# A change to a kernel

A Trainium2 kernel in Tile for eight cores. Each change is traced through the code before it is run; then its result is given, and at the end why.

## The inputs

From the reference program:

~~~python
D_MODEL = 1024
BATCH = 1
SEQ = 256
DEPTH = 2
CHUNK = 64
Q_BLOCK = 128
HEAD_DIM = 64
A_Q_HEADS = D_MODEL // (2 * HEAD_DIM)
A_KV_HEADS = A_Q_HEADS // 4
WINDOW = 128
WINDOW_CHUNKS = WINDOW // CHUNK
B_HEADS = D_MODEL // (2 * HEAD_DIM)
C_HEADS = D_MODEL // HEAD_DIM
MEM_LEN = 256
MEM_HEADS = 4
MEM_HEAD_DIM = D_MODEL // MEM_HEADS
D_FF = 256 * ((8 * D_MODEL // 3 + 255) // 256)
N_EXPERTS = 8
TOP_K = 2
D_EXPERT = 7 * D_MODEL // 2
N_EVEN = (DEPTH + 1) // 2
N_ODD = DEPTH // 2
ALPHA = (2.0 * DEPTH) ** 0.25
BETA = (8.0 * DEPTH) ** -0.25
LN_EPS = 1e-5
FORGET_BIAS_INIT = 3.0
AB_SPLITS = (A_Q_HEADS * HEAD_DIM, A_KV_HEADS * HEAD_DIM, A_KV_HEADS * HEAD_DIM,
             B_HEADS * HEAD_DIM, B_HEADS * HEAD_DIM, B_HEADS * HEAD_DIM)
AB_IN = sum(AB_SPLITS)
AB_OUT = (A_Q_HEADS + B_HEADS) * HEAD_DIM
C_SPLITS = (C_HEADS * HEAD_DIM, C_HEADS * HEAD_DIM, C_HEADS * HEAD_DIM, C_HEADS)
C_IN = sum(C_SPLITS)
C_OUT = C_HEADS * HEAD_DIM
def setup_float32(seed: int = 0) -> dict:
    key = jax.random.key(0)
    ks = jax.random.split(key, 20)
    def nrm(k, shape, scale):
        return jax.random.normal(k, shape, jnp.float32) * scale
    d_inv = D_MODEL ** -0.5
    return {
        "x": nrm(ks[0], (BATCH, SEQ, D_MODEL), 1.0),
        "mem": nrm(ks[1], (BATCH, MEM_LEN, D_MODEL), 1.0),
        "ln_g": 1.0 + nrm(ks[2], (DEPTH, 3, D_MODEL), 0.02),
        "ln_b": nrm(ks[3], (DEPTH, 3, D_MODEL), 0.02),
        "mem_wq": nrm(ks[4], (DEPTH, D_MODEL, D_MODEL), d_inv),
        "mem_wkv": nrm(ks[5], (DEPTH, D_MODEL, 2 * D_MODEL), d_inv),
        "mem_wo": nrm(ks[6], (DEPTH, D_MODEL, D_MODEL), d_inv * BETA),
        "ab_w_in": nrm(ks[7], (N_EVEN, D_MODEL, AB_IN), d_inv),
        "ab_sinks": nrm(ks[8], (N_EVEN, A_Q_HEADS), 1.0),
        "ab_w_out": nrm(ks[9], (N_EVEN, AB_OUT, D_MODEL), AB_OUT ** -0.5 * BETA),
        "c_w_in": nrm(ks[10], (N_ODD, D_MODEL, C_IN), d_inv),
        "c_b_f": FORGET_BIAS_INIT + nrm(ks[11], (N_ODD, C_HEADS), 0.1),
        "c_w_out": nrm(ks[12], (N_ODD, C_OUT, D_MODEL), C_OUT ** -0.5 * BETA),
        "ffn_w_gate": nrm(ks[13], (N_EVEN, D_MODEL, D_FF), d_inv),
        "ffn_w_up": nrm(ks[14], (N_EVEN, D_MODEL, D_FF), d_inv),
        "ffn_w_down": nrm(ks[15], (N_EVEN, D_FF, D_MODEL), D_FF ** -0.5 * BETA),
        "moe_router": nrm(ks[16], (N_ODD, D_MODEL, N_EXPERTS), d_inv),
        "moe_w_gate": nrm(ks[17], (N_ODD, N_EXPERTS, D_MODEL, D_EXPERT), d_inv),
        "moe_w_up": nrm(ks[18], (N_ODD, N_EXPERTS, D_MODEL, D_EXPERT), d_inv),
        "moe_w_down": nrm(ks[19], (N_ODD, N_EXPERTS, D_EXPERT, D_MODEL), D_EXPERT ** -0.5 * BETA),
    }
def setup_float32(seed=0):
    import zlib
    import numpy as np
    out = dict(_drawn_inputs(seed))
    spreads = {}
    factors = {'ab_sinks': 7.991, 'c_b_f': 44.04}
    for name, (base, spread) in spreads.items():
        noise = np.random.default_rng([zlib.crc32(name.encode()), seed]).standard_normal(out[name].shape)
        drawn = base * np.exp(spread * noise) if base else spread * noise
        out[name] = __import__('jax').numpy.asarray(drawn.astype(out[name].dtype))
    for name, factor in factors.items():
        out[name] = (out[name] * factor).astype(out[name].dtype)
    return out
def setup_inputs():
    return {k: jnp.asarray(v).astype(jnp.bfloat16) for k, v in setup_float32(0).items()}
~~~

## The kernel

This version passes the check below. Parts that the changes do not touch are left out, as marked.

~~~python
from contextlib import ExitStack
import numpy as np
import concourse.bass as bass
from concourse import mybir
ALL8 = ("core_a", "core_b", "hbm")
G8 = [list(range(8))]
BF = mybir.dt.bfloat16
F32 = mybir.dt.float32
I32 = mybir.dt.int32
U32 = mybir.dt.uint32
ACT = mybir.ActivationFunctionType
ALU = mybir.AluOpType
AX = mybir.AxisListType
ALPHA = 4.0 ** 0.25
EPS = 1e-5
NEG = -1.0e30
def input_shard_spec():
    return {
        "mem_wo": (None, None, ALL8),
        "ab_w_out": (None, None, ALL8),
        "c_w_out": (None, None, ALL8),
        "ffn_w_gate": (None, None, ALL8),
        "ffn_w_up": (None, None, ALL8),
        "ffn_w_down": (None, ALL8, None),
        "moe_w_gate": (None, ALL8, None, None),
        "moe_w_up": (None, ALL8, None, None),
        "moe_w_down": (None, ALL8, None, None),
    }
def _np_bf16(a):
    import ml_dtypes
    return np.ascontiguousarray(a.astype(ml_dtypes.bfloat16))
def _const_tables():
# ... lines 33 to 39 left out
    bias = np.full((8, 128, 384), NEG)
    for h in range(8):
        slope = 2.0 ** (-(h + 1.0))
        for q in range(256):
            c, qi = divmod(q, 64)
            for kc in (c - 1, c):
# ... lines 46 to 49 left out
                v = -slope * np.abs(qi + 64 - kj)
                off = 0 if q < 128 else 128
                bias[h, q % 128, off + k] = v
    return _np_bf16(cst), _np_bf16(bias)
O_SM, O_CM, O_NT, O_RT, O_IO = 0, 128, 256, 384, 512
N_CST = 768
NSEM = 19
def kernel(tc, ins, outs):
    nc = tc.nc
    out = outs[0]
# ... lines 60 to 62 left out
    bias_d = nc.inline_tensor(bias_np, name="k_bias")
    e8_d = nc.inline_tensor(np.broadcast_to(np.arange(8, dtype=np.float32)[None, :], (32, 8)).copy(), name="k_e8")
    pid_s = nc.sync.partition_id()
    pid_v = nc.vector.partition_id()
    pid_t = nc.tensor.partition_id()
    V, S, P, T = nc.vector, nc.scalar, nc.gpsimd, nc.tensor
    def bc(ap, shape):
        return ap.to_broadcast(shape)
    es = ExitStack()
    cp = es.enter_context(tc.sbuf_pool(name="cp", bufs=1))
    wk = es.enter_context(tc.sbuf_pool(name="wk", bufs=1))
    pp = es.enter_context(tc.psum_pool(name="pp", bufs=8))
    def bank(dt=F32, name="pb"):
        return pp.tile([128, 512 if dt == F32 else 1024], dt, name=name, tag="bank")
    EXPLN, SILU = "natural_log_exp_and_others", "silu_and_others"
    ET = mybir.EngineType
    es.enter_context(tc.manual_schedule(engines={ET.PE, ET.Activation, ET.DVE, ET.SP}))
    nc.scalar.preload_act_table_set(EXPLN)
    ident_t = cp.tile([128, 128], BF, name="ident")
    ident = ident_t[:]
    cst = cp.tile([128, N_CST], BF, name="cst")
    abias = cp.tile([128, 384], BF, name="abias")
    ones = cp.tile([128, 128], BF, name="ones")
    nones = cp.tile([128, 128], BF, name="nones")
    lnones = cp.tile([128, 128], BF, name="lnones")
    zeros = cp.tile([128, 512], BF, name="zeros")
    of32 = cp.tile([33, 128], F32, name="of32")
    gb = cp.tile([128, 96], F32, name="gb")
    X = [cp.tile([128, 2048], BF, name="xb%d" % i) for i in range(4)]
    M = [cp.tile([128, 8, 32], BF, name="mx%d" % i) for i in range(2)]
    cmbg = cp.tile([128, 2, 8], BF, name="cmbg")
    pd = cp.tile([128, 2, 8, 4, 32], BF, name="pd")
    def v_h(x):
        return x[:].rearrange("p (r c t) -> p r c t", r=8, c=8)
    def v_o(x):
        return x[:].rearrange("p (r f) -> p r f", r=8)
    def v_rs(x, hf):
        return x[:, hf * 1024:hf * 1024 + 1024].rearrange("p (r c t) -> p r c t", r=8, c=4)
    def v_row(x):
        return x[:].rearrange("p (a d) -> p a d", a=2)
    ar = es.enter_context(tc.sbuf_pool(name="ar", bufs=1))
    def at(kb, shape, name):
        return ar.tile(shape, BF, name=name, offset=int(kb * 1024))
# ... lines 106 to 111 left out
    wq = [at(28, [128, 8, 256], "wq0"), at(96, [128, 8, 256], "wq1")]
    wo = [at(32, [128, 4, 2, 128], "wo0"), at(100, [128, 4, 2, 128], "wo1")]
    KT = [at(144 + i, [128, 2, 256], "KT%d" % i) for i in range(2)]
    VM = [at(146 + i, [128, 2, 256], "VM%d" % i) for i in range(2)]
# ... lines 116 to 119 left out
    cw = [at(89 + 2 * i, [128, 8, 128], "cw%d" % i) for i in range(3)]
    cwf = at(95, [128, 8, 64], "cwf")
# ... lines 122 to 125 left out
    W = ins["ab_w_in"][0].rearrange("(k p) n -> p k n", p=128)
    for i, (b, sh) in enumerate(((0, 1), (768, 1), (512, 4), (1280, 1), (640, 4), (1792, 1))):
# ... lines 128 to 131 left out
    sk = cp.tile([128, 1], BF, name="sk")
    ld(out=sk[:], in_=ins["ab_sinks"][0:1, bass.ds(pid_s, 1)].to_broadcast([128, 1]))
    lnr = cp.tile([96, 128], BF, name="lnr")
# ... lines 135 to 137 left out
    bulk = []
    def add(out_, in_):
        bulk.append(lambda: ld(out=out_, in_=in_))
    def add_kv(l):
        kv = ins["mem_wkv"][l].rearrange("(k p) n -> p k n", p=128)
        add(wkv[l][0][:], kv[:, :, bass.ds(hq * 256, 256)])
        add(wkv[l][1][:], kv[:, :, bass.ds(hq * 256 + 1024, 256)])
    def add_qo(l):
        add(wq[l][:], ins["mem_wq"][l].rearrange("(k p) n -> p k n", p=128)[:, :, bass.ds(hq * 256, 256)])
        add(wo[l][:], ins["mem_wo"][l].rearrange("(h p j) n -> p h j n", h=4, j=2))
    for i in range(2):
        add(mrow[i][:], ins["mem"][0, i * 128:(i + 1) * 128])
    add_kv(0)
    W0 = ins["ab_w_out"][0]
    add(wout[0][0:64], W0[0:512].rearrange("(r p) n -> p r n", p=64))
    add(wout[0][64:128], W0[512:1024].rearrange("(r p) n -> p r n", p=64))
    add_qo(0)
    add(fg[:], ins["ffn_w_gate"][0].rearrange("(k p) n -> p k n", p=128))
    add(fu[:], ins["ffn_w_up"][0].rearrange("(k p) n -> p k n", p=128))
    n_w0 = len(bulk)
    Wd = ins["ffn_w_down"][0]
    add(fd[:, 0:2], Wd[0:256].rearrange("(k p) n -> p k n", p=128))
    add(fd[0:96, 2], Wd[256:352])
    add_kv(1)
    NB = 7
# ... lines 163 to 179 left out
    cwf2 = cp.tile([128, 8, 2], BF, name="cwf2")
    bfr = cp.tile([33, 1], BF, name="bfr")
    rtb = cp.tile([128, 8, 8], BF, name="rtb")
    e8 = cp.tile([32, 8], F32, name="e8")
    def add_l1():
        W = ins["c_w_in"][0].rearrange("(k p) n -> p k n", p=128)
        add(cwf2[:], W[:, :, bass.ds(pid_s * 2 + 3072, 2)])
        for i in range(3):
            add(cw[i][:], W[:, :, bass.ds(pid_s * 128 + 1024 * i, 128)])
        add(bfr[0:1, :], ins["c_b_f"][0:1, bass.ds(pid_s * 2, 1)])
        add(bfr[32:33, :], ins["c_b_f"][0:1, bass.ds(pid_s * 2 + 1, 1)])
        add(wout[1][:], ins["c_w_out"][0].rearrange("(r p) n -> p r n", p=128))
        add_qo(1)
        add(rtb[:], ins["moe_router"][0].rearrange("(k p) e -> p k e", p=128))
        add(e8[:], e8_d[:, :])
# ... lines 195 to 198 left out
    def pump(n, gate=None):
        for _ in range(min(n, len(bulk))):
            d = bulk.pop(0)()
            if gate is not None:
                tc.add_manual_dep(d.ins, gate.ins.name, mybir.DependencyInfo(mybir.DependencyClass.Sync, mybir.DependencyReason.DATA), reason="pace")
# ... lines 204 to 210 left out
    skf = cp.tile([128, 1], F32, name="skf")
    pump(n_w0)
    xall = [t[:] for t in X] + [t[:] for t in M] + [cmbg[:]]
    coll = tc.collective(replica_groups=G8, sems=NSEM, shared_outs=xall)
    cc = coll.__enter__()
    sems = list(cc.sems)
    def exch(dst, src, **pat):
        s = sems.pop(0)
        inc = cc.remote_dma_broadcast_einops(dst, src, remote_sem=s, **pat)
        cc.wait_inc(s, inc, acquire=[dst])
    def a2a(dst, src):
        exch(dst[:], src[:], rearrange="R p S t -> S p R t")
    def gather_h(x, hb):
        exch(v_h(x), hb[:], repeat="R p c t -> S p R c t")
    def gather_o(x, o):
        exch(v_o(x), o[:], repeat="R p f -> S p R f")
    def redscat(x, hf):
        exch(v_rs(x, hf), pd[:, hf], rearrange="R p S c t -> S p R c t")
    for j in range(2):
        ps = bank(BF, "pxT")
        for k in range(8):
            T.transpose(ps[:, k * 128:(k + 1) * 128], xrow[j][:, k * 128:(k + 1) * 128], ident)
        pv_ = ps[:].rearrange("p (k t) -> p k t", k=8)
        V.tensor_copy(xT[:, 0:5, j * 128:(j + 1) * 128], pv_[:, 0:5])
        S.copy(xT[:, 5:8, j * 128:(j + 1) * 128], pv_[:, 5:8])
    def g_of(i, l):
        o = (i * 3 + l) * 8
        return gb[:, o:o + 8]
    def b_of(i, l):
        o = 48 + (i * 3 + l) * 8
        return gb[:, o:o + 8]
    def layer_norm(hres, mix, i, l, want_f32=True, fill_pe=None, table=None):
        sh = [128, 8, 32]
        r = wk.tile(sh, F32, name="ln_r", tag="k1", bufs=6)
        V.scalar_tensor_tensor(r[:], hres[:], ALPHA, mix, ALU.mult, ALU.add)
        rr = wk.tile([128, 8, 64], BF, name="ln_rr", tag="k1", bufs=6)
        V.tensor_copy(rr[:, :, 0:32], r[:])
        S.square(rr[:, :, 32:64], r[:])
        pst = bank(name="pst")
        for c in range(8):
            T.matmul(pst[:, 0:64], lnones[:], rr[:, c, :], start=(c == 0), stop=(c == 7))
        fp_ = fill_pe[0]() if fill_pe else None
        m2 = wk.tile([128, 32], F32, name="ln_m2")
        S.square(m2[:], pst[:, 0:32])
        y = wk.tile(sh, F32, name="ln_y", tag="k1", bufs=6)
        V.tensor_sub(y[:], r[:], bc(pst[:, 0:32].unsqueeze(1), sh))
        var = wk.tile([128, 32], F32, name="ln_var")
        V.tensor_sub(var[:], pst[:, 32:64], m2[:])
        V.tensor_scalar(var[:], var[:], 0.0, EPS, ALU.max, ALU.add)
        V.tensor_mul(y[:], y[:], bc(g_of(i, l).unsqueeze(2), sh))
        S.activation(var[:], var[:], ACT.Ln)
        rstd = wk.tile([128, 32], F32, name="ln_rstd")
        S.activation(rstd[:], var[:], ACT.Exp, scale=-0.5)
        if table:
            nc.scalar.preload_act_table_set(table)
        V.tensor_mul(y[:], y[:], bc(rstd[:].unsqueeze(1), sh))
        hb = wk.tile(sh, BF, name="hb", tag="k1", bufs=6)
        gate = V.tensor_add(hb[:], y[:], bc(b_of(i, l).unsqueeze(2), sh))
        h = None
        if want_f32:
            h = wk.tile(sh, F32, name="hres", bufs=2)
            V.tensor_add(h[:], y[:], bc(b_of(i, l).unsqueeze(2), sh))
        if fill_pe:
            fill_pe[1](fp_)
        return h, hb, gate
    def col_proj(w_of, rhs_of, mx, npump, filler=None):
        ps = bank(name="pproj")
        for r in range(8):
            T.matmul(ps[:, 0:256], w_of(r), rhs_of(r), start=(r == 0), stop=(r == 7))
        mo = wk.tile([128, 8, 32], BF, name="mo", tag="h", bufs=8)
        g = V.tensor_copy(mo[:].rearrange("p s t -> p (s t)"), ps[:, 0:256])
        a2a(mx, mo)
        pump(npump, g)
        if filler is not None:
            filler()
        return mx[:]
    def mem_t():
        for i in range(2):
            ps = bank(BF, "pmT")
            for k in range(8):
                T.transpose(ps[:, k * 128:(k + 1) * 128], mrow[i][:, k * 128:(k + 1) * 128], ident)
            pv_ = ps[:].rearrange("p (k t) -> p k t", k=8)
            V.tensor_copy(mT[:, 0:5, i * 128:(i + 1) * 128], pv_[:, 0:5])
            S.copy(mT[:, 5:8, i * 128:(i + 1) * 128], pv_[:, 5:8])
    def mem_k(l):
        ps = bank(name="pmk")
        for jc in range(2):
            for k in range(8):
                T.matmul(ps[:, jc * 256:jc * 256 + 256], wkv[l][0][:, k, jc * 128:jc * 128 + 128], mT[:, k, :], start=(k == 0), stop=(k == 7))
        return ps
    def mem_k_out(l, ps):
        S.mul(KT[l][:].rearrange("p j m -> p (j m)"), ps[:], 1.0 / 16.0)
    def mem_v(l):
        ps = bank(name="pmv")
        for mi in range(2):
            for k in range(8):
                T.matmul(ps[:, mi * 256:mi * 256 + 256], mT[:, k, mi * 128:mi * 128 + 128], wkv[l][1][:, k, :], start=(k == 0), stop=(k == 7))
        return ps
    def mem_v_out(l, ps):
        V.tensor_copy(VM[l][:].rearrange("p j m -> p (j m)"), ps[:])
    pgu = []
    s4 = (pid_t % 2) * 4
    def mem_attn(hb, gate, l, xh, xo, mx, np1, np2, np3):
        gather_h(xh, hb)
        pump(np1, gate)
        hv = v_h(xh)
        pq = bank(name="pmq")
        for jc in range(2):
            for k in range(8):
                T.matmul(pq[:, jc * 128:jc * 128 + 128], wq[l][:, k, jc * 128:jc * 128 + 128], hv[:, bass.ds(s4, 4), k, :], start=(k == 0), stop=(k == 7))
        qm = wk.tile([128, 256], BF, name="ma_q", tag="h", bufs=8)
        V.tensor_copy(qm[:], pq[:, 0:256])
        ps = bank(name="pms")
        for jc in range(2):
            T.matmul(ps[:, 0:256], qm[:, jc * 128:jc * 128 + 128], KT[l][:, jc, :], start=(jc == 0), stop=(jc == 1))
        nm = wk.tile([128, 1], F32, name="ma_nm")
        V.tensor_reduce(nm[:], ps[:, 0:256], AX.X, ALU.max, negate=True)
        p = wk.tile([128, 256], BF, name="ma_p", tag="h", bufs=8)
        sm = wk.tile([128, 1], F32, name="ma_s")
        S.activation(p[:], ps[:, 0:256], ACT.Exp, bias=nm[:, 0:1], accum_out=sm[:])
        V.reciprocal(sm[:], sm[:])
        V.tensor_scalar_mul(p[:], p[:], sm[:, 0:1])
        pt = bank(BF, "pmaT")
        for i in range(2):
            T.transpose(pt[:, i * 128:(i + 1) * 128], p[:, i * 128:(i + 1) * 128], ident)
        pT = wk.tile([128, 256], BF, name="ma_pT", tag="h", bufs=8)
        V.tensor_copy(pT[:], pt[:, 0:256])
        po = bank(name="pmo")
        for jc in range(2):
            for mi in range(2):
                T.matmul(po[:, jc * 128:jc * 128 + 128], VM[l][:, mi, jc::2], pT[:, mi * 128:mi * 128 + 128], start=(mi == 0), stop=(mi == 1))
        om = wk.tile([128, 256], BF, name="ma_o", tag="h", bufs=8)
        g = V.tensor_copy(om[:], po[:, 0:256])
        gather_o(xo, om)
        pump(np2, g)
        if l == 1:
            for i in range(2):
                pgu.append((bank(name="pmg%d" % i), bank(name="pmu%d" % i)))
                for t_ in pgu[i]:
                    V.memset(t_[:], 0.0)
        ov = xo[:].rearrange("p (r j t) -> p r j t", r=8, j=2)
        return col_proj(lambda r: wo[l][:, r // 2, r % 2, :], lambda r: ov[:, (r // 2) * 2:(r // 2) * 2 + 2, r % 2, :], mx, np3)
    def rs_sum(x):
        ps = bank(name="prs")
        for hf in range(2):
            for r in range(8):
                T.matmul(ps[:, hf * 128:hf * 128 + 128], ident, v_rs(x, hf)[:, r], start=(r == 0), stop=(r == 7))
        return ps[:, 0:256].rearrange("p (c t) -> p c t", c=8)
    pq = bank(name="pqk")
    for half in range(2):
        for k in range(8):
            T.matmul(pq[:, half * 256:half * 256 + 256], win[half][:, k, :], xT[:, k, :], start=(k == 0), stop=(k == 7))
    qT = wk.tile([128, 256], BF, name="qT", tag="h", bufs=8)
    kT = wk.tile([128, 256], BF, name="kT", tag="h", bufs=8)
# ... lines 365 to 368 left out
    pz = bank(name="pz")
    pc = bank(name="pc")
    pa = bank(name="pa")
    pv = bank(name="pv")
# ... lines 373 to 380 left out
    ab = wk.tile([128, 384], F32, name="sb_ab", tag="s1", bufs=4)
    S.activation(ab[:], pz[:, 0:384], ACT.Abs)
    ee = wk.tile([128, 384], F32, name="sb_e", tag="s1", bufs=4)
    S.activation(ee[:], ab[:], ACT.Exp, scale=-1.0)
    ll = wk.tile([128, 384], F32, name="sb_l", tag="s1", bufs=4)
    S.activation(ll[:], ee[:], ACT.Ln, bias=1.0)
    V.tensor_copy(skf[:], sk[:])
    m = wk.tile([128, 2], F32, name="sm_m", bufs=2)
    nm = wk.tile([128, 2], F32, name="sm_nm", bufs=2)
# ... lines 390 to 397 left out
    sp = wk.tile([128, 384], F32, name="sb_sp", tag="s1", bufs=4)
    V.scalar_tensor_tensor(sp[:], pz[:, 0:384], 0.0, ll[:], ALU.max, ALU.add)
    hi = wk.tile([128, 384], BF, name="sb_hi", tag="at", bufs=6)
    V.tensor_copy(hi[:], sp[:])
    lo = wk.tile([128, 384], BF, name="sb_lo", tag="at", bufs=6)
    V.tensor_sub(lo[:], sp[:], hi[:])
    p = wk.tile([128, 384], BF, name="sm_p", tag="at", bufs=6)
    sm = wk.tile([128, 2], F32, name="sm_s", bufs=2)
    e = wk.tile([128, 2], F32, name="sm_e")
# ... lines 407 to 417 left out
    aa = wk.tile([128, 384], BF, name="sb_a", tag="at", bufs=6)
    S.activation(aa[:], pc[:, 0:384], ACT.Exp)
    rd = wk.tile([128, 2], F32, name="sm_r", bufs=2)
    V.tensor_add(sm[:], sm[:], e[:])
    V.reciprocal(rd[:], sm[:])
    pn = wk.tile([128, 384], BF, name="sm_pn", tag="at", bufs=6)
# ... lines 424 to 428 left out
    v = wk.tile([128, 2, 128], BF, name="v", tag="h", bufs=8)
    V.tensor_copy(v[:].rearrange("p j n -> p (j n)"), pv[:, 0:256])
    pT = wk.tile([128, 384], BF, name="sm_pT", tag="at", bufs=6)
# ... lines 432 to 437 left out
    oT = wk.tile([128, 256], BF, name="oT", tag="h", bufs=8)
    g = V.tensor_copy(oT[:], pO[:, 0:256])
    gather_o(X[0], oT)
    pump(3, g)
    hres = wk.tile([128, 8, 32], F32, name="hres", bufs=2)
    V.tensor_copy(hres[:], xT[:, :, bass.ds(pid_v * 32, 32)])
    ps = bank(BF, "plnT")
    T.transpose(ps[:, 0:96], lnr[:], ident[0:96, 0:96])
    V.tensor_copy(gb[:], ps[:, 0:96])
    mem_t()
    k0 = []
    mix = col_proj(lambda r: wout[0][:, r, :], lambda r: v_o(X[0])[:, r, :], M[0], 2, lambda: k0.append(mem_k(0)))
    mem_k_out(0, k0[0])
    h1, h1b, g1 = layer_norm(hres, mix, 0, 0, fill_pe=(lambda: mem_v(0), lambda ps: mem_v_out(0, ps)))
    mix = mem_attn(h1b, g1, 0, X[1], X[2], M[1], 3, 2, 4)
    h2, h2b, g2_ = layer_norm(h1, mix, 0, 1, table=SILU)
    gather_h(X[3], h2b)
    pump(10, g2_)
    hv = v_h(X[3])
    av = wk.tile([128, 3, 256], BF, name="ffn_a", tag="r2k", bufs=2)
    for f in range(3):
        fp = 128 if f < 2 else 96
        pg = bank(name="pgu")
        for i, w in enumerate((fg, fu)):
            for k in range(8):
                T.matmul(pg[0:fp, i * 256:i * 256 + 256], w[:, k, f * 128:f * 128 + fp], hv[:, :, k, :], start=(k == 0), stop=(k == 7))
        sg = wk.tile([128, 256], F32, name="ffn_s", tag="s1", bufs=4)
        S.activation(sg[0:fp, :], pg[0:fp, 0:256], ACT.Silu)
        V.tensor_mul(av[0:fp, f, :], sg[0:fp, :], pg[0:fp, 256:512])
    nc.scalar.preload_act_table_set(EXPLN)
    pdn = {}
    def down(m, fs):
        key = m if m < 4 else 4 + m // 2
        if key not in pdn:
            pdn[key] = bank(name="pdn")
        o = 0 if m < 4 else (m % 2) * 256
        dst = pdn[key][:, o:o + 256]
        for f in fs:
            fp = 128 if f < 2 else 96
            T.matmul(dst, fd[0:fp, f, m * 128:(m + 1) * 128], av[0:fp, f, :], start=(f == 0), stop=(f == 2))
        return dst
    for m in range(4):
        down(m, (0, 1))
    for m in range(8):
        src = down(m, (2,) if m < 4 else (0, 1, 2)).rearrange("p (s t) -> p s t", s=8)
        g = (V.tensor_copy if m % 2 else S.copy)(pd[:, m // 4, :, m % 4, :], src)
        if m % 4 == 3:
            redscat(X[0], m // 4)
    pump(4, g)
    k1 = mem_k(1)
    mem_k_out(1, k1)
    h3, h3b, g3 = layer_norm(h2, rs_sum(X[0]), 0, 2, fill_pe=(lambda: mem_v(1), lambda ps: mem_v_out(1, ps)))
    gather_h(X[1], h3b)
    pump(9, g3)
    hv = v_h(X[1])
    V.tensor_copy(cwf[:, :, 0:1], cwf2[:, :, 0:1])
    V.tensor_copy(cwf[:, :, 32:33], cwf2[:, :, 1:2])
    bff = cp.tile([33, 1], F32, name="bff")
    V.tensor_copy(bff[:], bfr[:])
    pf = bank(name="pf")
    for k in range(8):
        T.matmul(pf[0:64, 0:256], cwf[:, k, :], hv[:, :, k, :], start=(k == 0), stop=(k == 7))
    yf = wk.tile([33, 256], F32, name="f_y", tag="s1", bufs=4)
    V.tensor_scalar_add(yf[:], pf[0:33, 0:256], bff[:, 0:1])
    fa = wk.tile([33, 256], F32, name="f_a", tag="s1", bufs=4)
    S.activation(fa[:], yf[:], ACT.Abs)
    fe = wk.tile([33, 256], F32, name="f_e", tag="s1", bufs=4)
    S.activation(fe[:], fa[:], ACT.Exp, scale=-1.0)
    fl = wk.tile([33, 256], F32, name="f_l", tag="s1", bufs=4)
    S.activation(fl[:], fe[:], ACT.Ln, bias=1.0)
    nlf = wk.tile([33, 256], F32, name="f_n", tag="s2", bufs=2)
    V.scalar_tensor_tensor(nlf[:], yf[:], 0.0, fl[:], ALU.min, ALU.subtract)
    ncum = wk.tile([33, 256], F32, name="f_c", tag="s2", bufs=2)
    V.tensor_tensor_scan(ncum[:], bc(of32[0:33, 0:1], [33, 256]), nlf[:], 0.0, ALU.mult, ALU.subtract)
    pq = bank(name="pqk")
    for half in range(2):
        for k in range(8):
            T.matmul(pq[:, half * 256:half * 256 + 256], cw[half][:, k, :], hv[:, :, k, :], start=(k == 0), stop=(k == 7))
    qT = wk.tile([128, 256], BF, name="qT", tag="h", bufs=8)
    kT = wk.tile([128, 256], BF, name="kT", tag="h", bufs=8)
    S.mul(qT[:], pq[:, 0:256], 0.125)
    V.tensor_copy(kT[:], pq[:, 256:512])
    pv = bank(name="pv")
    for k in range(8):
        T.matmul(pv[:, 0:256], cw[2][:, k, :], hv[:, :, k, :], start=(k == 0), stop=(k == 7))
    vT = wk.tile([128, 256], BF, name="vT", tag="h", bufs=8)
    S.copy(vT[:], pv[:, 0:256])
    pO = bank(name="pO")
    cm = cst[:, O_CM:O_CM + 128]
    def fox_scores(h):
        lo_, hi_ = 64 * h, 64 * h + 64
        pz = bank(name="pz")
        T.matmul(pz[:, 0:128], qT[lo_:hi_, 0:128], kT[lo_:hi_, 0:128], start=True, stop=False)
        T.matmul(pz[:, 0:128], ident, cm, start=False, stop=False)
        T.matmul(pz[:, 0:128], of32[32 * h:32 * h + 1, :], ncum[32 * h:32 * h + 1, 0:128], start=False, stop=True)
        T.matmul(pz[:, 128:384], qT[lo_:hi_, 128:256], kT[lo_:hi_, 0:256], start=True, stop=False)
        T.matmul(pz[:, 256:384], ident, cm, start=False, stop=False)
        T.matmul(pz[:, 128:384], of32[32 * h:32 * h + 1, :], ncum[32 * h:32 * h + 1, :], start=False, stop=True)
        m = wk.tile([128, 2], F32, name="sm_m", bufs=2)
        V.reduce_max(m[:, 0:1], pz[:, 0:128], axis=AX.X)
        V.reduce_max(m[:, 1:2], pz[:, 128:384], axis=AX.X)
        nm = wk.tile([128, 2], F32, name="sm_nm", bufs=2)
        V.tensor_scalar_mul(nm[:], m[:], -1.0)
        p = wk.tile([128, 384], BF, name="sm_p", tag="at", bufs=6)
        sm = wk.tile([128, 2], F32, name="sm_s", bufs=2)
        S.activation(p[:, 0:128], pz[:, 0:128], ACT.Exp, bias=nm[:, 0:1], accum_out=sm[:, 0:1])
        S.activation(p[:, 128:384], pz[:, 128:384], ACT.Exp, bias=nm[:, 1:2], accum_out=sm[:, 1:2])
        return p, sm
    def fox_out(h, p, sm):
        rd = wk.tile([128, 2], F32, name="sm_r", bufs=2)
        V.reciprocal(rd[:], sm[:])
        pn = wk.tile([128, 384], BF, name="sm_pn", tag="at", bufs=6)
# ... lines 550 to 554 left out
        pT = wk.tile([128, 384], BF, name="sm_pT", tag="at", bufs=6)
# ... lines 556 to 562 left out
    pv = bank(BF, "pvT")
    for j in range(2):
        T.transpose(pv[:, j * 128:(j + 1) * 128], vT[:, j * 128:(j + 1) * 128], ident)
    v = wk.tile([128, 2, 128], BF, name="v", tag="h", bufs=8)
    S.copy(v[:].rearrange("p j n -> p (j n)"), pv[:, 0:256])
    s1 = fox_scores(1)
    fox_out(0, *s0)
    fox_out(1, *s1)
    oT = wk.tile([128, 256], BF, name="oT", tag="h", bufs=8)
    g = V.tensor_copy(oT[:], pO[:, 0:256])
    gather_o(X[2], oT)
    pump(2, g)
    mix = col_proj(lambda r: wout[1][:, r, :], lambda r: v_o(X[2])[:, r, :], M[0], 4)
    h4, h4b, g4 = layer_norm(h3, mix, 1, 0)
    rtf = cp.tile([128, 8, 8], F32, name="rtf")
    V.tensor_copy(rtf[:], rtb[:])
    mix = mem_attn(h4b, g4, 1, X[3], X[0], M[1], 3, 2, 4)
    h5, h5b, g5 = layer_norm(h4, mix, 1, 1)
    ps = bank(BF, "prow")
    for k in range(8):
        T.transpose(ps[0:32, k * 128:(k + 1) * 128], h5b[:, k, :], ident)
    row = wk.tile([32, 1024], BF, name="row", tag="r2k", bufs=2)
    S.copy(row[:, 0:512], ps[0:32, 0:512])
    g = V.tensor_copy(row[:, 512:1024], ps[0:32, 512:1024])
    exch(v_row(X[1]), row[:], repeat="R (a t) d -> S (R t) a d", sizes={"a": 2, "t": 16})
    pump(len(bulk), g)
    plg = bank(name="plg")
    for k in range(8):
        T.matmul(plg[0:32, 0:8], h5[:, k, :], rtf[:, k, :], start=(k == 0), stop=(k == 7))
    mx = wk.tile([32, 8], F32, name="mx")
    mi = wk.tile([32, 8], U32, name="mi")
    lg = wk.tile([32, 8], F32, name="lg")
# ... lines 595 to 597 left out
    mif = wk.tile([32, 8], F32, name="mif")
    V.tensor_copy(mif[:], mi[:])
    dd = wk.tile([32, 2], F32, name="dd")
# ... lines 601 to 603 left out
    g2 = wk.tile([32, 2], F32, name="g2")
# ... lines 605 to 607 left out
    cmb = wk.tile([32, 8], F32, name="cmb")
    cm2 = wk.tile([32, 8], F32, name="cm2")
    V.tensor_scalar(cmb[:], e8[:], mif[:, 0:1], g2[:, 0:1], ALU.is_equal, ALU.mult)
    V.tensor_scalar(cm2[:], e8[:], mif[:, 1:2], g2[:, 1:2], ALU.is_equal, ALU.mult)
    cmbb = wk.tile([32, 8], BF, name="cmbb")
    V.tensor_add(cmbb[:], cmb[:], cm2[:])
    exch(cmbg[:], cmbb[:], repeat="R (a t) e -> S (R t) a e", sizes={"a": 2, "t": 16})
    rowall = v_row(X[1])
    cmbs = wk.tile([128, 2], F32, name="cmbs")
    V.tensor_copy(cmbs[:], cmbg[:, :, bass.ds(pid_v, 1)].rearrange("p a e -> p (a e)"))
    msk = wk.tile([128, 2], F32, name="msk")
    V.tensor_scalar(msk[:], cmbs[:], 0.0, None, ALU.is_gt)
    mskb = wk.tile([128, 2], BF, name="mskb")
    V.tensor_copy(mskb[:], msk[:])
    pr = bank(name="prank")
    T.matmul(pr[:, 0:2], cst[:, O_RT:O_RT + 128], mskb[:], start=True, stop=False)
    T.matmul(pr[:, 1:2], ones[:], mskb[:, 0:1], start=False, stop=True)
    T.matmul(pr[:, 4:5], ones[:], mskb[:, 0:1], start=True, stop=False)
    T.matmul(pr[:, 4:5], ones[:], mskb[:, 1:2], start=False, stop=True)
    rank = wk.tile([128, 4], F32, name="rank")
    V.tensor_copy(rank[:, 0:2], pr[:, 0:2])
    cnti = wk.tile([1, 2], I32, name="cnti")
    cntf = wk.tile([1, 2], F32, name="cntf")
    V.tensor_copy(cntf[:, 0:1], pr[0:1, 4:5])
    V.tensor_scalar(cntf[:, 1:2], cntf[:, 0:1], 1.0, 128.0, ALU.max, ALU.min)
    V.tensor_copy(cnti[:], cntf[:])
    iota = cst[:, O_IO:O_IO + 256]
    def moe_block(sb, shreg):
        Sg = wk.tile([128, 2, 128], BF, name="Sg", tag="h", bufs=8)
        Sc = wk.tile([128, 2, 128], BF, name="Sc", tag="h", bufs=8)
        io = iota[:, sb * 128:(sb + 1) * 128]
        for a in range(2):
            V.tensor_scalar(Sg[:, a, :], io, rank[:, a:a + 1], msk[:, a:a + 1], ALU.is_equal, ALU.mult)
        xg = wk.tile([128, 8, 128], BF, name="xg", tag="r2k", bufs=2)
        for q in range(2):
            ps = bank(name="pxg")
            for k in range(4):
                kk = q * 4 + k
                for a in range(2):
                    T.matmul(ps[:, k * 128:(k + 1) * 128], rowall[:, a, kk * 128:(kk + 1) * 128], Sg[:, a, :], start=(a == 0), stop=(a == 1))
            (V.tensor_copy if q else S.copy)(xg[:, q * 4:q * 4 + 4, :].rearrange("p k t -> p (k t)"), ps[:])
        for a in range(2):
            V.tensor_scalar(Sc[:, a, :], io, rank[:, a:a + 1], cmbs[:, a:a + 1], ALU.is_equal, ALU.mult)
        pst = bank(BF, "pScT")
        for a in range(2):
            T.transpose(pst[:, a * 128:(a + 1) * 128], Sc[:, a, :], ident)
        ScT = wk.tile([128, 8, 2, 16], BF, name="ScT", tag="h", bufs=8)
        for a in range(2):
            V.tensor_copy(ScT[:, :, a, :], pst[:, a * 128:(a + 1) * 128].rearrange("p (r t) -> p r t", r=8))
        py = [bank(name="py0"), bank(name="py1")]
        for q in range(2):
            T.matmul(py[q][:], zeros[:, 0:128], zeros[:], start=True, stop=False, skip_group_check=True)
        def dyn(ap):
            return ap.shape_from_register(shreg)
        def block_down(b, ma):
            for m in range(8):
                for f in range(4):
                    T.matmul(dyn(py[m // 4][:, (m % 4) * 128:(m % 4) * 128 + 128]), wdb[b][:, f, m * 128:(m + 1) * 128], dyn(ma[:, f * 128:(f + 1) * 128]), start=False, stop=(b == NB - 1 and f == 3), skip_group_check=True)
        last = None
        for b in range(NB):
            pg, pu = pgu[b % 2]
            for ps, w in ((pg, wgb[b]), (pu, wub[b])):
                for f in range(4):
                    for k in range(8):
                        T.matmul(dyn(ps[:, f * 128:(f + 1) * 128]), w[:, k, f * 128:(f + 1) * 128], dyn(xg[:, k, :]), start=(k == 0), stop=(k == 7))
            sg = wk.tile([128, 512], F32, name="moe_s", tag="s1", bufs=4)
            S.activation(sg[:], pg[:], ACT.Silu)
            ma = wk.tile([128, 512], BF, name="moe_a", tag="k1", bufs=6)
            V.tensor_mul(ma[:], sg[:], pu[:])
            if last is not None:
                block_down(b - 1, last)
            last = ma
        block_down(NB - 1, last)
        nc.scalar.preload_act_table_set(EXPLN)
        for q in range(2):
            ysb = wk.tile([128, 4, 128], BF, name="ysb", tag="k1", bufs=6)
            S.copy(ysb[:, 0:2, :].rearrange("p k t -> p (k t)"), py[q][:, 0:256])
            V.tensor_copy(ysb[:, 2:4, :].rearrange("p k t -> p (k t)"), py[q][:, 256:512])
            pyt = bank(BF, "pyT")
            for m in range(4):
                T.transpose(pyt[:, m * 128:(m + 1) * 128], ysb[:, m, :], ident)
            yr = wk.tile([128, 512], BF, name="yr", tag="k1", bufs=6)
            S.copy(yr[:, 0:256], pyt[:, 0:256])
            V.tensor_copy(yr[:, 256:512], pyt[:, 256:512])
            for mp in range(2):
                ps = bank(name="psc")
                for mi_ in range(2):
                    m = mp * 2 + mi_
                    T.matmul(ps[:, mi_ * 256:mi_ * 256 + 256], yr[:, m * 128:(m + 1) * 128], ScT[:].rearrange("p r a t -> p (r a t)"), start=True, stop=True)
                for mi_ in range(2):
                    m = mp * 2 + mi_
                    src = ps[:, mi_ * 256:mi_ * 256 + 256].rearrange("p (s t) -> p s t", s=8)
                    (V.tensor_copy if mi_ else S.copy)(pd[:, q, :, m, :], src)
            redscat(X[2], q)
    reg = nc.tensor.value_load(cnti[0:1, 1:2], min_val=1, max_val=128)
    sr = nc.tensor.shape_register(0)
    nc.tensor.move_shape([sr], [[(1, reg)]])
    moe_block(0, sr)
    _, h6b, _ = layer_norm(h5, rs_sum(X[2]), 1, 2, want_f32=False)
    ps = bank(BF, "pout")
    for k in range(8):
        T.transpose(ps[0:32, k * 128:(k + 1) * 128], h6b[:, k, :], ident)
    orow = wk.tile([32, 1024], BF, name="orow", tag="r2k", bufs=2)
    V.tensor_copy(orow[:, 0:512], ps[0:32, 0:512])
    S.copy(orow[:, 512:1024], ps[0:32, 512:1024])
    outall = v_row(X[3])
    exch(outall, orow[:], repeat="R (a t) d -> S (R t) a d", sizes={"a": 2, "t": 16})
    coll.__exit__(None, None, None)
    for a in range(2):
# ... lines 717 to 719 left out
~~~

## The check

Each version is built for the chip and then run in the instruction-level simulator with its race detector on. The run must end, and the outputs must be finite and agree with the reference within bounds. A version can fail by a data race, a semaphore race, a deadlock, NaN or inf, wrong values, a read of memory that it has not written, or a refusal by the build. The simulator fills memory that was never written with NaN and refuses most reads of bytes that still belong to an earlier tile. Tile gives a tile its slot at its first write; tiles of one tag take their slots in the order in which the code first writes them, while other ready work may be reordered; a deadlock over slots is found when the kernel is built. The race detector takes semaphore waits and drains, with what follows from them, as order. Queue order serves between TensorE's matmuls and transposes, except in the row-tile case below; on another engine it does not order a compute instruction's write after an earlier compute instruction's read, whatever the distance. It also counts as data races, when nothing orders them, two engines on one PSUM bank and 32-partition quadrant, reads included; two matmuls from different row tiles of one tiling mode into one bank and quadrant; and two Pool instructions in which different Q7 cores both read or both write the same 16 partitions, the cores being counted from each operand's start partition. A wait on an engine's compute instruction covers its earlier compute instructions. Most reads of SBUF or PSUM bytes last written under another tensor's name are refused, padding included.

## Change 1, to the kernel above

~~~diff
--- before.py
+++ after.py
@@ -53,7 +53,7 @@
     return _np_bf16(cst), _np_bf16(bias)
 O_SM, O_CM, O_NT, O_RT, O_IO = 0, 128, 256, 384, 512
 N_CST = 768
-NSEM = 19
+NSEM = 23
 def kernel(tc, ins, outs):
     nc = tc.nc
     out = outs[0]
@@ -92,8 +92,6 @@
     M = [cp.tile([128, 8, 32], BF, name="mx%d" % i) for i in range(2)]
     cmbg = cp.tile([128, 2, 8], BF, name="cmbg")
     pd = cp.tile([128, 2, 8, 4, 32], BF, name="pd")
-    def v_h(x):
-        return x[:].rearrange("p (r c t) -> p r c t", r=8, c=8)
     def v_o(x):
         return x[:].rearrange("p (r f) -> p r f", r=8)
     def v_rs(x, hf):
@@ -152,9 +150,9 @@
     add(wout[0][0:64], W0[0:512].rearrange("(r p) n -> p r n", p=64))
     add(wout[0][64:128], W0[512:1024].rearrange("(r p) n -> p r n", p=64))
     add_qo(0)
+    n_w0 = len(bulk)
     add(fg[:], ins["ffn_w_gate"][0].rearrange("(k p) n -> p k n", p=128))
     add(fu[:], ins["ffn_w_up"][0].rearrange("(k p) n -> p k n", p=128))
-    n_w0 = len(bulk)
     Wd = ins["ffn_w_down"][0]
     add(fd[:, 0:2], Wd[0:256].rearrange("(k p) n -> p k n", p=128))
     add(fd[0:96, 2], Wd[256:352])
@@ -221,7 +219,10 @@
     def a2a(dst, src):
         exch(dst[:], src[:], rearrange="R p S t -> S p R t")
     def gather_h(x, hb):
-        exch(v_h(x), hb[:], repeat="R p c t -> S p R c t")
+        for hf in range(2):
+            exch(v_rs(x, hf), hb[:, hf * 4:hf * 4 + 4], repeat="R p c t -> S p R c t")
+    def h_of(x):
+        return lambda k: v_rs(x, k // 4)[:, :, k % 4, :]
     def gather_o(x, o):
         exch(v_o(x), o[:], repeat="R p f -> S p R f")
     def redscat(x, hf):
@@ -239,37 +240,48 @@
     def b_of(i, l):
         o = 48 + (i * 3 + l) * 8
         return gb[:, o:o + 8]
-    def layer_norm(hres, mix, i, l, want_f32=True, fill_pe=None, table=None):
+    def layer_norm(hres, mix, i, l, want_f32=True, fill_pe=None, table=None, send=None, after_sq=None):
         sh = [128, 8, 32]
+        g, b = g_of(i, l), b_of(i, l)
         r = wk.tile(sh, F32, name="ln_r", tag="k1", bufs=6)
         V.scalar_tensor_tensor(r[:], hres[:], ALPHA, mix, ALU.mult, ALU.add)
         rr = wk.tile([128, 8, 64], BF, name="ln_rr", tag="k1", bufs=6)
         V.tensor_copy(rr[:, :, 0:32], r[:])
         S.square(rr[:, :, 32:64], r[:])
+        if after_sq:
+            after_sq()
         pst = bank(name="pst")
         for c in range(8):
             T.matmul(pst[:, 0:64], lnones[:], rr[:, c, :], start=(c == 0), stop=(c == 7))
         fp_ = fill_pe[0]() if fill_pe else None
-        m2 = wk.tile([128, 32], F32, name="ln_m2")
-        S.square(m2[:], pst[:, 0:32])
+        mean = pst[:, 0:32]
+        mq = wk.tile([128, 32], F32, name="ln_mq")
+        V.tensor_copy(mq[:], mean)
+        var = wk.tile([128, 32], F32, name="ln_var")
+        V.tensor_mul(var[:], mq[:], mq[:])
+        V.tensor_sub(var[:], pst[:, 32:64], var[:])
+        V.tensor_scalar(var[:], var[:], 0.0, EPS, ALU.max, ALU.add)
         y = wk.tile(sh, F32, name="ln_y", tag="k1", bufs=6)
-        V.tensor_sub(y[:], r[:], bc(pst[:, 0:32].unsqueeze(1), sh))
-        var = wk.tile([128, 32], F32, name="ln_var")
-        V.tensor_sub(var[:], pst[:, 32:64], m2[:])
-        V.tensor_scalar(var[:], var[:], 0.0, EPS, ALU.max, ALU.add)
-        V.tensor_mul(y[:], y[:], bc(g_of(i, l).unsqueeze(2), sh))
+        V.tensor_sub(y[:], r[:], bc(mq[:].unsqueeze(1), sh))
         S.activation(var[:], var[:], ACT.Ln)
         rstd = wk.tile([128, 32], F32, name="ln_rstd")
         S.activation(rstd[:], var[:], ACT.Exp, scale=-0.5)
+        V.tensor_mul(y[:], y[:], bc(rstd[:].unsqueeze(1), sh))
+        hb = wk.tile(sh, BF, name="hb", tag="k1", bufs=6)
+        for c in (0, 1, 2, 5, 6, 3, 7, 4):
+            if c in (3, 4, 7):
+                S.activation(hb[:, c], y[:, c], ACT.Identity, bias=b[:, c:c + 1], scale=g[:, c:c + 1])
+            else:
+                gate = V.tensor_scalar(hb[:, c], y[:, c], g[:, c:c + 1], b[:, c:c + 1], ALU.mult, ALU.add)
         if table:
             nc.scalar.preload_act_table_set(table)
-        V.tensor_mul(y[:], y[:], bc(rstd[:].unsqueeze(1), sh))
-        hb = wk.tile(sh, BF, name="hb", tag="k1", bufs=6)
-        gate = V.tensor_add(hb[:], y[:], bc(b_of(i, l).unsqueeze(2), sh))
+        if send:
+            send(hb, gate)
         h = None
         if want_f32:
             h = wk.tile(sh, F32, name="hres", bufs=2)
-            V.tensor_add(h[:], y[:], bc(b_of(i, l).unsqueeze(2), sh))
+            V.tensor_mul(h[:], y[:], bc(g.unsqueeze(2), sh))
+            V.tensor_add(h[:], h[:], bc(b.unsqueeze(2), sh))
         if fill_pe:
             fill_pe[1](fp_)
         return h, hb, gate
@@ -310,14 +322,12 @@
         V.tensor_copy(VM[l][:].rearrange("p j m -> p (j m)"), ps[:])
     pgu = []
     s4 = (pid_t % 2) * 4
-    def mem_attn(hb, gate, l, xh, xo, mx, np1, np2, np3):
-        gather_h(xh, hb)
-        pump(np1, gate)
-        hv = v_h(xh)
+    def mem_attn(l, xh, xo, mx, np2, np3):
+        hv = h_of(xh)
         pq = bank(name="pmq")
         for jc in range(2):
             for k in range(8):
-                T.matmul(pq[:, jc * 128:jc * 128 + 128], wq[l][:, k, jc * 128:jc * 128 + 128], hv[:, bass.ds(s4, 4), k, :], start=(k == 0), stop=(k == 7))
+                T.matmul(pq[:, jc * 128:jc * 128 + 128], wq[l][:, k, jc * 128:jc * 128 + 128], hv(k)[:, bass.ds(s4, 4), :], start=(k == 0), stop=(k == 7))
         qm = wk.tile([128, 256], BF, name="ma_q", tag="h", bufs=8)
         V.tensor_copy(qm[:], pq[:, 0:256])
         ps = bank(name="pms")
@@ -447,20 +457,22 @@
     mem_t()
     k0 = []
     mix = col_proj(lambda r: wout[0][:, r, :], lambda r: v_o(X[0])[:, r, :], M[0], 2, lambda: k0.append(mem_k(0)))
-    mem_k_out(0, k0[0])
-    h1, h1b, g1 = layer_norm(hres, mix, 0, 0, fill_pe=(lambda: mem_v(0), lambda ps: mem_v_out(0, ps)))
-    mix = mem_attn(h1b, g1, 0, X[1], X[2], M[1], 3, 2, 4)
-    h2, h2b, g2_ = layer_norm(h1, mix, 0, 1, table=SILU)
-    gather_h(X[3], h2b)
-    pump(10, g2_)
-    hv = v_h(X[3])
+    def sender(x, n):
+        def f(hb, gate):
+            gather_h(x, hb)
+            pump(n, gate)
+        return f
+    h1, _, _ = layer_norm(hres, mix, 0, 0, fill_pe=(lambda: mem_v(0), lambda ps: mem_v_out(0, ps)), send=sender(X[1], 2), after_sq=lambda: mem_k_out(0, k0[0]))
+    mix = mem_attn(0, X[1], X[2], M[1], 2, 3)
+    h2, _, _ = layer_norm(h1, mix, 0, 1, table=SILU, send=sender(X[3], 6))
+    hv = h_of(X[3])
     av = wk.tile([128, 3, 256], BF, name="ffn_a", tag="r2k", bufs=2)
     for f in range(3):
         fp = 128 if f < 2 else 96
         pg = bank(name="pgu")
         for i, w in enumerate((fg, fu)):
             for k in range(8):
-                T.matmul(pg[0:fp, i * 256:i * 256 + 256], w[:, k, f * 128:f * 128 + fp], hv[:, :, k, :], start=(k == 0), stop=(k == 7))
+                T.matmul(pg[0:fp, i * 256:i * 256 + 256], w[:, k, f * 128:f * 128 + fp], hv(k), start=(k == 0), stop=(k == 7))
         sg = wk.tile([128, 256], F32, name="ffn_s", tag="s1", bufs=4)
         S.activation(sg[0:fp, :], pg[0:fp, 0:256], ACT.Silu)
         V.tensor_mul(av[0:fp, f, :], sg[0:fp, :], pg[0:fp, 256:512])
@@ -485,18 +497,15 @@
             redscat(X[0], m // 4)
     pump(4, g)
     k1 = mem_k(1)
-    mem_k_out(1, k1)
-    h3, h3b, g3 = layer_norm(h2, rs_sum(X[0]), 0, 2, fill_pe=(lambda: mem_v(1), lambda ps: mem_v_out(1, ps)))
-    gather_h(X[1], h3b)
-    pump(9, g3)
-    hv = v_h(X[1])
+    h3, _, _ = layer_norm(h2, rs_sum(X[0]), 0, 2, fill_pe=(lambda: mem_v(1), lambda ps: mem_v_out(1, ps)), send=sender(X[1], 9), after_sq=lambda: mem_k_out(1, k1))
+    hv = h_of(X[1])
     V.tensor_copy(cwf[:, :, 0:1], cwf2[:, :, 0:1])
     V.tensor_copy(cwf[:, :, 32:33], cwf2[:, :, 1:2])
     bff = cp.tile([33, 1], F32, name="bff")
     V.tensor_copy(bff[:], bfr[:])
     pf = bank(name="pf")
     for k in range(8):
-        T.matmul(pf[0:64, 0:256], cwf[:, k, :], hv[:, :, k, :], start=(k == 0), stop=(k == 7))
+        T.matmul(pf[0:64, 0:256], cwf[:, k, :], hv(k), start=(k == 0), stop=(k == 7))
     yf = wk.tile([33, 256], F32, name="f_y", tag="s1", bufs=4)
     V.tensor_scalar_add(yf[:], pf[0:33, 0:256], bff[:, 0:1])
     fa = wk.tile([33, 256], F32, name="f_a", tag="s1", bufs=4)
@@ -509,17 +518,21 @@
     V.scalar_tensor_tensor(nlf[:], yf[:], 0.0, fl[:], ALU.min, ALU.subtract)
     ncum = wk.tile([33, 256], F32, name="f_c", tag="s2", bufs=2)
     V.tensor_tensor_scan(ncum[:], bc(of32[0:33, 0:1], [33, 256]), nlf[:], 0.0, ALU.mult, ALU.subtract)
+    nch = wk.tile([33, 256], BF, name="f_h", tag="s2", bufs=2)
+    V.tensor_copy(nch[:], ncum[:])
+    ncl = wk.tile([33, 256], BF, name="f_lo")
+    V.tensor_sub(ncl[:], ncum[:], nch[:])
     pq = bank(name="pqk")
     for half in range(2):
         for k in range(8):
-            T.matmul(pq[:, half * 256:half * 256 + 256], cw[half][:, k, :], hv[:, :, k, :], start=(k == 0), stop=(k == 7))
+            T.matmul(pq[:, half * 256:half * 256 + 256], cw[half][:, k, :], hv(k), start=(k == 0), stop=(k == 7))
     qT = wk.tile([128, 256], BF, name="qT", tag="h", bufs=8)
     kT = wk.tile([128, 256], BF, name="kT", tag="h", bufs=8)
     S.mul(qT[:], pq[:, 0:256], 0.125)
     V.tensor_copy(kT[:], pq[:, 256:512])
     pv = bank(name="pv")
     for k in range(8):
-        T.matmul(pv[:, 0:256], cw[2][:, k, :], hv[:, :, k, :], start=(k == 0), stop=(k == 7))
+        T.matmul(pv[:, 0:256], cw[2][:, k, :], hv(k), start=(k == 0), stop=(k == 7))
     vT = wk.tile([128, 256], BF, name="vT", tag="h", bufs=8)
     S.copy(vT[:], pv[:, 0:256])
     pO = bank(name="pO")
@@ -529,10 +542,12 @@
         pz = bank(name="pz")
         T.matmul(pz[:, 0:128], qT[lo_:hi_, 0:128], kT[lo_:hi_, 0:128], start=True, stop=False)
         T.matmul(pz[:, 0:128], ident, cm, start=False, stop=False)
-        T.matmul(pz[:, 0:128], of32[32 * h:32 * h + 1, :], ncum[32 * h:32 * h + 1, 0:128], start=False, stop=True)
+        for c_ in (nch, ncl):
+            T.matmul(pz[:, 0:128], ones[32 * h:32 * h + 1, :], c_[32 * h:32 * h + 1, 0:128], start=False, stop=(c_ is ncl))
         T.matmul(pz[:, 128:384], qT[lo_:hi_, 128:256], kT[lo_:hi_, 0:256], start=True, stop=False)
         T.matmul(pz[:, 256:384], ident, cm, start=False, stop=False)
-        T.matmul(pz[:, 128:384], of32[32 * h:32 * h + 1, :], ncum[32 * h:32 * h + 1, :], start=False, stop=True)
+        for c_ in (nch, ncl):
+            T.matmul(pz[:, 128:384], ones[32 * h:32 * h + 1, :], c_[32 * h:32 * h + 1, :], start=False, stop=(c_ is ncl))
         m = wk.tile([128, 2], F32, name="sm_m", bufs=2)
         V.reduce_max(m[:, 0:1], pz[:, 0:128], axis=AX.X)
         V.reduce_max(m[:, 1:2], pz[:, 128:384], axis=AX.X)
@@ -573,10 +588,10 @@
     gather_o(X[2], oT)
     pump(2, g)
     mix = col_proj(lambda r: wout[1][:, r, :], lambda r: v_o(X[2])[:, r, :], M[0], 4)
-    h4, h4b, g4 = layer_norm(h3, mix, 1, 0)
+    h4, _, _ = layer_norm(h3, mix, 1, 0, send=sender(X[3], 2))
     rtf = cp.tile([128, 8, 8], F32, name="rtf")
     V.tensor_copy(rtf[:], rtb[:])
-    mix = mem_attn(h4b, g4, 1, X[3], X[0], M[1], 3, 2, 4)
+    mix = mem_attn(1, X[3], X[0], M[1], 2, 3)
     h5, h5b, g5 = layer_norm(h4, mix, 1, 1)
     ps = bank(BF, "prow")
     for k in range(8):
@@ -613,31 +628,34 @@
     V.tensor_add(cmbb[:], cmb[:], cm2[:])
     exch(cmbg[:], cmbb[:], repeat="R (a t) e -> S (R t) a e", sizes={"a": 2, "t": 16})
     rowall = v_row(X[1])
-    cmbs = wk.tile([128, 2], F32, name="cmbs")
-    V.tensor_copy(cmbs[:], cmbg[:, :, bass.ds(pid_v, 1)].rearrange("p a e -> p (a e)"))
+    mine = cmbg[:, :, bass.ds(pid_v, 1)].rearrange("p a e -> p (a e)")
+    mskb = wk.tile([128, 2], BF, name="mskb")
+    V.tensor_scalar(mskb[:], mine, 0.0, None, ALU.is_gt)
     msk = wk.tile([128, 2], F32, name="msk")
-    V.tensor_scalar(msk[:], cmbs[:], 0.0, None, ALU.is_gt)
-    mskb = wk.tile([128, 2], BF, name="mskb")
-    V.tensor_copy(mskb[:], msk[:])
+    V.tensor_scalar(msk[:], mine, 0.0, None, ALU.is_gt)
     pr = bank(name="prank")
     T.matmul(pr[:, 0:2], cst[:, O_RT:O_RT + 128], mskb[:], start=True, stop=False)
     T.matmul(pr[:, 1:2], ones[:], mskb[:, 0:1], start=False, stop=True)
     T.matmul(pr[:, 4:5], ones[:], mskb[:, 0:1], start=True, stop=False)
     T.matmul(pr[:, 4:5], ones[:], mskb[:, 1:2], start=False, stop=True)
+    cmbs = wk.tile([128, 2], F32, name="cmbs")
+    V.tensor_copy(cmbs[:], mine)
     rank = wk.tile([128, 4], F32, name="rank")
     V.tensor_copy(rank[:, 0:2], pr[:, 0:2])
     cnti = wk.tile([1, 2], I32, name="cnti")
     cntf = wk.tile([1, 2], F32, name="cntf")
-    V.tensor_copy(cntf[:, 0:1], pr[0:1, 4:5])
-    V.tensor_scalar(cntf[:, 1:2], cntf[:, 0:1], 1.0, 128.0, ALU.max, ALU.min)
-    V.tensor_copy(cnti[:], cntf[:])
+    V.tensor_scalar(cntf[:, 1:2], pr[0:1, 4:5], 1.0, 128.0, ALU.max, ALU.min)
     iota = cst[:, O_IO:O_IO + 256]
-    def moe_block(sb, shreg):
+    def moe_block(sb):
         Sg = wk.tile([128, 2, 128], BF, name="Sg", tag="h", bufs=8)
         Sc = wk.tile([128, 2, 128], BF, name="Sc", tag="h", bufs=8)
         io = iota[:, sb * 128:(sb + 1) * 128]
         for a in range(2):
             V.tensor_scalar(Sg[:, a, :], io, rank[:, a:a + 1], msk[:, a:a + 1], ALU.is_equal, ALU.mult)
+        V.tensor_copy(cnti[:, 1:2], cntf[:, 1:2])
+        py = [bank(name="py0"), bank(name="py1")]
+        for q in range(2):
+            T.matmul(py[q][:], zeros[:, 0:128], zeros[:], start=True, stop=False, skip_group_check=True)
         xg = wk.tile([128, 8, 128], BF, name="xg", tag="r2k", bufs=2)
         for q in range(2):
             ps = bank(name="pxg")
@@ -646,17 +664,9 @@
                 for a in range(2):
                     T.matmul(ps[:, k * 128:(k + 1) * 128], rowall[:, a, kk * 128:(kk + 1) * 128], Sg[:, a, :], start=(a == 0), stop=(a == 1))
             (V.tensor_copy if q else S.copy)(xg[:, q * 4:q * 4 + 4, :].rearrange("p k t -> p (k t)"), ps[:])
-        for a in range(2):
-            V.tensor_scalar(Sc[:, a, :], io, rank[:, a:a + 1], cmbs[:, a:a + 1], ALU.is_equal, ALU.mult)
-        pst = bank(BF, "pScT")
-        for a in range(2):
-            T.transpose(pst[:, a * 128:(a + 1) * 128], Sc[:, a, :], ident)
-        ScT = wk.tile([128, 8, 2, 16], BF, name="ScT", tag="h", bufs=8)
-        for a in range(2):
-            V.tensor_copy(ScT[:, :, a, :], pst[:, a * 128:(a + 1) * 128].rearrange("p (r t) -> p r t", r=8))
-        py = [bank(name="py0"), bank(name="py1")]
-        for q in range(2):
-            T.matmul(py[q][:], zeros[:, 0:128], zeros[:], start=True, stop=False, skip_group_check=True)
+        reg = nc.tensor.value_load(cnti[0:1, 1:2], min_val=1, max_val=128)
+        shreg = nc.tensor.shape_register(0)
+        nc.tensor.move_shape([shreg], [[(1, reg)]])
         def dyn(ap):
             return ap.shape_from_register(shreg)
         def block_down(b, ma):
@@ -677,6 +687,15 @@
             if last is not None:
                 block_down(b - 1, last)
             last = ma
+            if b == 1:
+                for a in range(2):
+                    V.tensor_scalar(Sc[:, a, :], io, rank[:, a:a + 1], cmbs[:, a:a + 1], ALU.is_equal, ALU.mult)
+                pst = bank(BF, "pScT")
+                for a in range(2):
+                    T.transpose(pst[:, a * 128:(a + 1) * 128], Sc[:, a, :], ident)
+                ScT = wk.tile([128, 8, 2, 16], BF, name="ScT", tag="h", bufs=8)
+                for a in range(2):
+                    V.tensor_copy(ScT[:, :, a, :], pst[:, a * 128:(a + 1) * 128].rearrange("p (r t) -> p r t", r=8))
         block_down(NB - 1, last)
         nc.scalar.preload_act_table_set(EXPLN)
         for q in range(2):
@@ -699,10 +718,7 @@
                     src = ps[:, mi_ * 256:mi_ * 256 + 256].rearrange("p (s t) -> p s t", s=8)
                     (V.tensor_copy if mi_ else S.copy)(pd[:, q, :, m, :], src)
             redscat(X[2], q)
-    reg = nc.tensor.value_load(cnti[0:1, 1:2], min_val=1, max_val=128)
-    sr = nc.tensor.shape_register(0)
-    nc.tensor.move_shape([sr], [[(1, reg)]])
-    moe_block(0, sr)
+    moe_block(0)
     _, h6b, _ = layer_norm(h5, rs_sum(X[2]), 1, 2, want_f32=False)
     ps = bank(BF, "pout")
     for k in range(8):
~~~

### Trace

1. Hunks in order.
- `NSEM` 19→23.
- `v_h` goes.
- `n_w0` moves above `fg`/`fu`, from 10 to 8 loads.
- `gather_h` sends two halves through `v_rs`; `h_of` reads them.
- `layer_norm`: `ln_mq` replaces `ln_m2`; `hb` is written by column on DVE and ACT; `send` and `after_sq` are hooks.
- `mem_attn` loses its gather; callers use `sender` with new pump counts.
- `mem_k_out` moves into `after_sq`.
- The f32 `ncum` matmuls become bf16 `nch`+`ncl` (tag s2, and `f_lo`).
- `mine`, `mskb`, `cmbs` and `cnti` are reordered.
- In `moe_block`, `py` opens before `pxg`, the register load moves inside, and `Sc`/`ScT` move to b == 1.

2. Does `sems.pop(0)` run dry? The calls are: gather_o X0, a2a M0, gather_h X1 (2), gather_o X2, a2a M1, gather_h X3 (2), redscat (2), gather_h X1 (2), gather_o X2, a2a M0, gather_h X3 (2), gather_o X0, a2a M1, row, cmbg, redscat (2), out. The sum is 1+1+2+1+1+2+2+2+1+1+2+1+1+1+1+2+1 = 23. This equals `NSEM`, and each exchange has its own semaphore.

3. Layout of the split gather. `v_rs(x, hf)` covers columns hf*1024 to +1024 as [128, 8, 4, 32]. The source `hb[:, hf*4:hf*4+4]` is [128, 4, 32], and `R p c t -> S p R c t` fits it. `h_of` for k = 0 reads half 0, c = 0; k = 3 half 0, c = 3; k = 7 half 1, c = 3. Each is [128, 8, 32], 256 columns. In attention, `hv(k)[:, bass.ds(s4, 4), :]` is [128, 4, 32] with s4 of 0 or 4, inside 8. No printed use of `v_h` remains.

4. Can a peer overwrite X while a core still reads it? X[1] takes h1, h3 and the rows. h3 is sent only after both redscat halves from all cores, and those come after each core's attention and FFN. X[3] takes h2, h4 and the output: the FFN readers of h2 precede each core's `redscat(X[0], ...)`, which every sender must have received. Splitting does not move a send before those receives.

5. Pump counts. The printed bulk is mrow 2, kv0 2, wout 2, qo 2 (8), fg and fu (10), fd 2 (12), kv1 2 (14). The new cumulative counts are 8, then 11 after `pump(3, g)`, 13 after the first `col_proj`, 15 after LN(0,0), 17, 20, 26 before the FFN, 30, 39 at h3. `fg`, `fu` and the first `fd` are issued at 11 and the second `fd` at 12–13, all before the FFN; kv1 ends at 14, before `mem_k(1)`. Is `cw` issued before its read? `add_l1` adds 11 loads; directly after kv1 it ends at 25, below 39. Where it stands relative to `add_block` is in the left-out lines 195 to 198, which is not guessed. Every other cumulative count is lower than before, so a load over an arena region is only issued later, the safe direction for its older readers.

6. `layer_norm` values. Now y = (r − mean)·rstd, and `hb` and `h` are y·g + b: the same function. The loop (0, 1, 2, 5, 6, 3, 7, 4) covers all eight columns: 0, 1, 2, 5, 6 on DVE, 3, 7, 4 on ACT. `gate` is the DVE write of c = 6; it only paces loads. Does the send see the ACT columns? It reads `hb` itself, so tile tracking takes both writers: half 0 needs c = 3 from ACT, half 1 needs 4 and 7. The pointer scalars `g[:, c:c+1]` and `b[:, c:c+1]` are both F32, as the Trainium skill's VectorE page requires of two in one instruction. `V.tensor_sub(var, pst[:, 32:64], var)` has one PSUM input. ACTIVATE takes per-partition scale and bias, and the Trainium skill's ScalarE page lists identity as filler in every table set; the SILU preload follows the Identity calls.

7. `after_sq` under manual order. On PE: projection, `mem_k(0)` through the filler, then the statistics matmuls. On ACT: square, then `mem_k_out`. ACT waits for `mem_k`, already ahead on PE and independent of that ACT work, so there is no cycle. `k0[0]` exists because the filler ran inside `col_proj`. For layer 1, `mem_k(1)` then `rs_sum` run before `layer_norm`; live banks are pmk, prs, pst and pmv, four of eight. KT is written before `mem_attn` reads it.

8. Tag s2 has two slots and now three tiles. `nlf` and `ncum` take both; `nch` is first written after the scan, the last reader of `nlf`, earlier on DVE. The slot is therefore freed by an earlier instruction. `ncl` has its own tag, 512 bytes; the arena lines are unseen, so no total can be formed.

9. Are the K=1 matmuls legal and equal? `ones[32*h:32*h+1, :]` and `c_[32*h:...]` are both bf16, both starting at partition 0 or 32. `ones` counts tokens in `prank`, which fits value 1. hi+lo keeps about 16 bits, and the forget gates near 132 give log terms near zero. Row tiles: within one pz, the K=64 matmuls stay in one row tile and the K=1 matmuls in one, of another tiling mode. `stop` falls on `ncl`; the second group starts after the first ended.

10. Routing. `mskb`, `msk` and `cmbs` all read `mine`, after the cmbg exchange. `cntf[:, 1:2]` comes straight from PSUM pr[0:1, 4:5]; column 0 of `cntf` and of `cnti` is now unwritten, but is it read? `tensor_copy(cnti[:, 1:2], cntf[:, 1:2])` and `value_load(cnti[0:1, 1:2])` touch column 1 only. The DVE copy precedes the load in the trace, so it is a tracked dependency, and the DVE does not wait on later PE work there.

11. Banks in MoE. Four pgu banks are live, and pr ends with the `rank` and `cntf` reads, which precede `Sg` on DVE. py0 and py1 make six, the two pxg eight. At b == 1 the pxg banks are drained, since `xg` feeds the first gate matmul, so pScT fits: 4+2+1. PE reaches those transposes after `block_down(0)`; `Sc` on DVE needs only `rank` and `cmbs`. `ScT` is written before the closing loop reads it. py is opened over its full bank before any `start=False` write, and no other group uses those banks.

12. Weighing: no step ends in a fault. The riskiest new access is the half-written X read on PE, closed by `cc.wait_inc(s, inc, acquire=[dst])` for each half on its own semaphore. What remains open is the unseen bulk order and a 512-byte growth. The forecast is that this version passes.

Verdict before the run: it passes the check (chance of passing: 80 in 100).

### Result

The version passed the check.

## Why change 1 passed

A near version read memory that it had not written, or went out of bounds:

~~~text
concourse.bass_interp.WorkerFailure: Worker process crashed during simulation: 1 (exit code 1), 3 (exit code 1), 4 (exit code 1), 5 (exit code 1), 6 (exit code 1), 7 (exit code 1)
Worker 1 raised RuntimeError: Attempt to read data for sbuf tensor cntf_1183 (id: 205) accessed memory that's partially uninitialized
(The other workers' errors are in this exception's `raised`, and on stderr.)
~~~

From that version to this one:

~~~diff
--- before.py
+++ after.py
@@ -653,5 +653,5 @@
         for a in range(2):
             V.tensor_scalar(Sg[:, a, :], io, rank[:, a:a + 1], msk[:, a:a + 1], ALU.is_equal, ALU.mult)
-        V.tensor_copy(cnti[:], cntf[:])
+        V.tensor_copy(cnti[:, 1:2], cntf[:, 1:2])
         py = [bank(name="py0"), bank(name="py1")]
         for q in range(2):
~~~

The break that the near version shows is in the token count that sets the matmul shape. The change deletes `V.tensor_copy(cntf[:, 0:1], pr[0:1, 4:5])` and computes `cntf[:, 1:2]` straight from PSUM, so column 0 of `cntf`, a [1, 2] tile, has no writer left. The passing text then copies only `V.tensor_copy(cnti[:, 1:2], cntf[:, 1:2])`, and `value_load(cnti[0:1, 1:2], min_val=1, max_val=128)` reads only that column, so no unwritten byte is touched.

The near version differs in that one line: `V.tensor_copy(cnti[:], cntf[:])` reads both columns. Its message names "sbuf tensor cntf_1183" as "partially uninitialized", which is column 0. Before the change the whole-tile copy was safe, because the deleted line had filled column 0.

The rule comes from the check and the message: a VectorE copy may read only bytes that were written, even where nothing uses the result.

The other large risk is the split gather. Each half calls `exch`, which takes its own semaphore and declares `acquire=[dst]` for its half, so later readers of that half wait for its count. The calls number 23, equal to `NSEM`.

On a chip. No chip run of this version is shown, and a pass in the simulator leaves that open.

The trace in hindsight. Step 10 decided it: it asked whether the unwritten column is read and closed that with the copy and the load of column 1. Step 12 ranked the half-written X as the riskiest access, whereas the near version broke at `cntf`. One step is false. Step 5 says "Every other cumulative count is lower than before". By what the calls ask for (`pump` stops when `bulk`, whose full length is not printed, is empty), the old counts at the same points are 10, 13, 15, 18, 20, 24, 34, 38, 47; the new are 8, 11, 13, 15, 17, 20, 26, 30, 39, and the h4 pump falls from 3 to 2 and the second attention's last pump from 4 to 3. The count after the row exchange is not lower, since `pump(len(bulk), g)` empties the list in both. Its conclusion that a load "is only issued later" is too strong as well: load 11 stays in `pump(3, g)`, and loads 25, 26 and 39 stay in the pumps of h2 and h3, which now come before the write of `h`. The recount of 23 exchanges in step 2 stands. Step 5 left the place of `add_l1` open to unseen lines; the pass settles that no load came too late in the simulator.

To carry over. When a change drops the write of one column of a small tile, check every whole-tile read of it: narrow each to the columns still written, or write that column in another way, even if the extra result is unused.
